# A change to a kernel

A Trainium2 kernel in raw Bass. Each change is traced through the code before it is run; then its result is given, and at the end why.

## The inputs

From the reference program:

~~~python
D_MODEL = 1024
BATCH = 1
SEQ = 1024
DEPTH = 1
CHUNK = 64
N_META = 16
BLOCK = 128
HEAD_DIM = 64
SWA_WINDOW = 128
SWA_WIN_CHUNKS = SWA_WINDOW // CHUNK
SWA_Q_HEADS = 8
SWA_KV_HEADS = 2
SWA_GROUP = SWA_Q_HEADS // SWA_KV_HEADS
SWA_WIDTH = SWA_Q_HEADS * HEAD_DIM
SWA_KV_WIDTH = SWA_KV_HEADS * HEAD_DIM
FOX_HEADS = 8
FOX_WIDTH = FOX_HEADS * HEAD_DIM
RMS_EPS = 1e-6
ATTN_SCALE = HEAD_DIM ** -0.5
NEG_INF = -1e30
IN_SPLITS = (SWA_WIDTH, SWA_KV_WIDTH, SWA_KV_WIDTH, SWA_WIDTH,
             FOX_WIDTH, FOX_WIDTH, FOX_WIDTH, FOX_WIDTH, FOX_HEADS,
             D_MODEL, D_MODEL)
D_IN = sum(IN_SPLITS)
kernel_name = "hybrid_swa_sink_fox_gated_block"
_drawn_inputs = setup_inputs
def setup_inputs(seed: int = 0) -> dict:
    key = jax.random.key(seed)
    ks = jax.random.split(key, 12)
    f32 = jnp.float32
    x = jax.random.normal(ks[0], (BATCH, SEQ, D_MODEL), f32)
    meta_tokens = jax.random.normal(ks[1], (N_META, D_MODEL), f32)
    g_pre = 1.0 + 0.1 * jax.random.normal(ks[2], (DEPTH, D_MODEL), f32)
    w_in = jax.random.normal(ks[3], (DEPTH, D_MODEL, D_IN), f32) * D_MODEL ** -0.5
    b_forget = 3.0 + 0.5 * jax.random.normal(ks[4], (DEPTH, FOX_HEADS), f32)
    b_gate = 0.1 * jax.random.normal(ks[5], (DEPTH, 2, D_MODEL), f32)
    sinks = 0.5 * jax.random.normal(ks[6], (DEPTH, SWA_KV_HEADS, SWA_GROUP), f32)
    w_up_swa = jax.random.normal(ks[7], (DEPTH, SWA_WIDTH, D_MODEL), f32) * SWA_WIDTH ** -0.5
    w_up_fox = jax.random.normal(ks[8], (DEPTH, FOX_WIDTH, D_MODEL), f32) * FOX_WIDTH ** -0.5
    w_out = jax.random.normal(ks[9], (DEPTH, D_MODEL, D_MODEL), f32) * D_MODEL ** -0.5
    g_post = 1.0 + 0.1 * jax.random.normal(ks[10], (DEPTH, D_MODEL), f32)
    return {"x": x, "meta_tokens": meta_tokens, "g_pre": g_pre, "w_in": w_in,
            "b_forget": b_forget, "b_gate": b_gate, "sinks": sinks,
            "w_up_swa": w_up_swa, "w_up_fox": w_up_fox, "w_out": w_out, "g_post": g_post}
def setup_inputs(seed=0):
    import zlib
    import numpy as np
    out = dict(_drawn_inputs(seed))
    spreads = {}
    factors = {}
    for name, (base, spread) in spreads.items():
        noise = np.random.default_rng([zlib.crc32(name.encode()), seed]).standard_normal(out[name].shape)
        drawn = base * np.exp(spread * noise) if base else spread * noise
        out[name] = __import__('jax').numpy.asarray(drawn.astype(out[name].dtype))
    for name, factor in factors.items():
        out[name] = (out[name] * factor).astype(out[name].dtype)
    return out
~~~

## The kernel

This version passes the check below. Parts that the changes do not touch are left out, as marked.

~~~python
from contextlib import ExitStack
import numpy as np
import concourse.bass as bass
from concourse import mybir
F32 = mybir.dt.float32
F32R = mybir.dt.float32r
BF16 = mybir.dt.bfloat16
ALU = mybir.AluOpType
ACT = mybir.ActivationFunctionType
P = 128
D_MODEL = 1024
SEQ = 1024
N_META = 16
LENGTH = SEQ + N_META
HEAD = 64
HEADS = 8
CHUNK = 64
KT = D_MODEL // P
HK = KT // 2
NQ = SEQ // P
NK = NQ + 1
BANK = 512
EPS = 1e-6
SCALE = HEAD ** -0.5
MASK = -1e30
BIG = 3e38
PAIRS = 4
W_SWA = N_META + CHUNK + P
F_LOW = 32
A_ROWS = N_META + CHUNK
HALF = N_META + BANK
COL_QA, COL_KA, COL_VA, COL_ZA = 0, 512, 640, 768
COL_QF, COL_KF, COL_VF, COL_ZF = 1280, 1792, 2304, 2816
COL_FF, COL_GA, COL_GF = 3328, 3336, 4360
TOKENS = [(0, N_META + 2 * P)] + [(N_META + 2 * P * x, 2 * P) for x in range(1, 4)]
PLAIN = [("f", 0), ("ks", 0), ("kf", 0), ("vs", 0), ("vf", 0), ("kf", 1), ("vf", 1), ("kf", 2), ("vf", 2), ("vf", 3),
         ("kf", 3)]
COUPLES = ([(("qf", x), ("qf", x + 1)) for x in (0, 2)] + [(("qs", x), ("qs", x + 1)) for x in (0, 2)]
           + [(("zs", x), ("zs", x + 1)) for x in (0, 2)] + [(("zf", x), ("zf", x + 1)) for x in (0, 2)]
           + [((b, x), (b, x + 1)) for b in ("ga", "gf") for x in (0, 2, 4, 6)])
N_COUPLES = len(COUPLES)
U_RING = 4
V_RING = 4
EARLY_CHUNKS = 12
POOL_GAINS = (3, 4, 6, 7, 8)
SLOTS_A = 4
OPS = 7
PRODUCT_BANKS = 6
SLOTS_B = 6
MAX_BANK, MAX_RING = 6, 2
MAX_START, MAX_PER_HEAD = 13, 11
S_BANKS, MS_BANKS, Y_BANKS, Y_SWA_BANK = (6, 7, 4), (0, 5), (1, 2), 3
S_RING = len(S_BANKS)
PT_RING = 6
PSWA_RING = 2
PROB_RING = 3
FIRST_SLOT = 2
REC_UNITS = ((4, 5, 6, 7, 8), (2, 3, 4, 5, 5))
SECOND_LOADS = ((2, "load_queries", 0), (3, "load_keys", 0), (4, "load_values", 0), (8, "load_z", 0),
                (9, "load_keys", 1), (10, "load_queries", 1), (11, "load_values", 1), (12, "load_z", 1))
NEXT_LOADS = ((1, "load_queries", None), (3, "load_keys", None), (5, "load_values", None), (6, "load_z", None))
UP_BANK = {(0, 0, 0): 6, (0, 0, 1): 7, (1, 0, 0): 4, (1, 0, 1): 3, (0, 1, 0): 1, (0, 1, 1): 0, (1, 1, 0): 5,
           (1, 1, 1): 2}
UP_SLOTS = 3
AGAIN_RING = 3
def steepness(hh):
    return 2.0 ** -hh
# ... lines 68 to 70 left out
    def chunk(e, c):
        kind, j = PLAIN[e]
        st = dict(kind="project", name=PLAIN[e], entry=e, c=c, t0=TOKENS[c][0], w=TOKENS[c][1], k=count["chunk"])
        count["chunk"] += 1
        return st
    def drain(ch):
        st = dict(kind="drain", ch=ch)
        if ch["name"][0] in ("ks", "kf"):
            st["use"] = count["stage"]
            count["stage"] += 2
            st["high"] = count["high"]
            count["high"] += 1
        else:
            count["plain"] += 1
            st["plain"] = count["plain"]
        return st
    def values(e):
        groups = []
        for x, tiles in enumerate((range(0, 4), range(4, 8), range(8, 9))):
            who = ("act", "dve")[count["group"] % 2]
            count[who] += 1
            groups.append(dict(g=count["group"], who=who, n=count[who], tiles=list(tiles), use=count["stage"]))
            count["group"] += 1
            count["stage"] += 1
        return dict(kind="values", entry=e, name=PLAIN[e], groups=groups)
# ... lines 96 to 100 left out
    last = []
# ... lines 102 to 119 left out
        last = now
# ... lines 121 to 157 left out
def products():
    out = []
    for p in range(N_COUPLES + 1):
        if p < N_COUPLES:
            out.append((p, "A11"))
        if p:
            out += [(p - 1, "S4"), (p - 1, "A22")]
        if p < N_COUPLES - 1:
            out += [(p, "S2"), (p, "S1"), (p, "A12"), (p, "S3")]
        elif p == N_COUPLES - 1:
            out += [(p, "A12"), (p, "S2"), (p, "S1"), (p, "S3")]
    return out
def maxima_steps():
    out, n = {}, 0
    for head in range(HEADS):
        start = MAX_START + MAX_PER_HEAD * head
        todo = [(t, x, c0, w, x == len(pieces_of(t)) - 1) for t in range(NQ) for x, (c0, w) in enumerate(pieces_of(t))]
        for y, (t, x, c0, w, last) in enumerate(todo):
            out.setdefault(start + y // 2, []).append(dict(head=head, t=t, x=x, c0=c0, w=w, last=last, n=n,
                                                           final=y == len(todo) - 1))
            n += 1
    return out, n
def pieces_of(t):
    n = t + 1
    k = -(-(N_META + P * n) // BANK)
    per = sorted(n // k + (1 if x < n % k else 0) for x in range(k))
    out, at = [], 0
    for x, c in enumerate(per):
        w = P * c + (N_META if x == 0 else 0)
        out.append((at, w))
        at += w
    return out
def key_tile(q, i):
    r0 = max(BANK * q, P * i - N_META if i else 0)
    w = BANK * (q + 1) - r0
    keys = min(P, LENGTH - P * i)
    shift = r0 - (P * i - N_META)
    masked = min(P - shift, w) if shift < P else 0
    return r0, w, keys, masked, shift
def attention_steps():
    steps = []
    def score(i):
        return item("score", i)
    def trans(i):
        return item("trans", i)
    def item(kind, i):
        return dict(kind=kind, i=i, j=i // NQ, t=i % NQ)
    ITEMS = PAIRS * NQ
# ... lines 206 to 212 left out
        first, last = i == 0, i == 4 * q + 4
# ... lines 214 to 274 left out
    for st in steps:
# ... lines 276 to 302 left out
def build(nc, x, meta_tokens, g_pre, w_in, b_forget, b_gate, sinks, w_up_swa, w_up_fox, w_out, g_post,
# ... lines 304 to 307 left out
    maxima, n_maxima = maxima_steps()
# ... lines 309 to 316 left out
    neg_c_dram = nc.dram_tensor("neg_c_dram", (HEADS, LENGTH), F32).ap()
    kd = nc.dram_tensor("k_dram", (PAIRS + 1, 2, P, LENGTH), F32).ap()
    qd = nc.dram_tensor("q_dram", (2 * PAIRS, 2, P, SEQ), F32).ap()
    vd = nc.dram_tensor("v_dram", (PAIRS + 1, LENGTH, P), F32).ap()
    zd = nc.dram_tensor("z_dram", (2 * PAIRS, P, SEQ), F32).ap()
    gd = nc.dram_tensor("g_dram", (2, KT, P, SEQ), F32).ap()
    max_dram = nc.dram_tensor("max_dram", (HEADS, NQ, P), F32).ap()
    windows = nc.dram_tensor("k_windows", (2, P, NQ, W_SWA), F32).ap()
    with ExitStack() as ctx:
        def sb(name, shape, dt=F32, on=ctx):
            return on.enter_context(nc.sbuf_tensor(name, shape, dt))
        def sem(name):
            return ctx.enter_context(nc.semaphore(name))
        PS = ctx.enter_context(nc.psum_tensor("PS", [P, 8, BANK], F32))
# ... lines 331 to 389 left out
        max_q = sb("max_q", [P, SEQ], F32R, on=ph1)
        max_k = sb("max_k", [P, LENGTH], F32R, on=ph1)
# ... lines 392 to 395 left out
        QA, QB, KA, KB, VF = [None] * 2, [None] * 2, [None] * 2, [None] * 2, [None] * 2
        def query_tiles(n):
            QA[n] = sb(f"QA{n}", [P, 2, SEQ], F32R, on=ph2)
            QB[n] = sb(f"QB{n}", [P, 2, SEQ], F32R, on=ph2)
        def key_tiles(n):
            KA[n] = sb(f"KA{n}", [P, 2, LENGTH], F32R, on=ph2)
            KB[n] = sb(f"KB{n}", [P, 2, LENGTH], F32R, on=ph2)
# ... lines 403 to 445 left out
        def up_tiles(n):
            up_hi[n] = sb(f"up_hi{n}", [P, KT, P], F32R, on=ph3)
            once = ExitStack()
            up_raw[n] = sb(f"up_raw{n}", [P, KT, P], on=once)
            once.close()
            up_lo[n] = sb(f"up_lo{n}", [P, KT, P], F32R, on=ph3)
# ... lines 452 to 459 left out
        ph3.close()
        ident_b = const[:, 0:P]
        causal = const[:, P:2 * P]
        alibi = const[:, 2 * P:]
        def sems(name, n):
            return [sem(f"{name}{i}") for i in range(n)]
        x_loaded = sems("x_loaded", NQ + 1)
        w_loaded = sems("w_loaded", 4)
        const_loaded = sem("const_loaded")
        bf_loaded = sem("bf_loaded")
        g_pre_loaded = sem("g_pre_loaded")
        ident_loaded = sem("ident_loaded")
        neg_c_stored = sem("neg_c_stored")
        staged_a = sems("staged_a", SLOTS_A)
        staged_b = sems("staged_b", SLOTS_B)
        windows_stored = sem("windows_stored")
        dve_chain = sem("dve_chain")
# ... lines 477 to 492 left out
        f_step = sem("f_step")
        f_back = sem("f_back")
        neg_c_ready = sem("neg_c_ready")
        transposed = sem("transposed")
        group_freed = {"act": sem("group_freed_act"), "dve": sem("group_freed_dve")}
        t_val_ready = sem("t_val_ready")
        t_hi_ready = sem("t_hi_ready")
        t_ready = sem("t_ready")
        sums_ready = sem("sums_ready")
        op_hi_ready = sem("op_hi_ready")
        op_ready = sem("op_ready")
        product_done = sem("product_done")
        e1_ready = sem("e1_ready")
        max_loaded = sem("max_loaded")
        max_c_loaded = sem("max_c_loaded")
        max_scored = sem("max_scored")
        max_reduced = sem("max_reduced")
        max_rounded = sem("max_rounded")
        max_turned = sem("max_turned")
        max_copied = sem("max_copied")
        max_stored = sem("max_stored")
        folded = sem("folded")
        consumed = sem("consumed")
        finished = sem("finished")
        halves_cleared = sem("halves_cleared")
        swa_loaded = sem("swa_loaded")
        v_swa_loaded = sem("v_swa_loaded")
        q_swa_loaded = sems("q_swa_loaded", 2)
        fox_first = sems("fox_first", 2)
        fox_loaded = sems("fox_loaded", PAIRS)
        halves_ready = sems("halves_ready", 2)
        z_loaded = sems("z_loaded", 2 * PAIRS)
        ms_filled = sem("ms_filled")
        ms_freed = {"dve": sem("ms_freed_dve"), "act": sem("ms_freed_act")}
# ... lines 527 to 541 left out
        y_split = sem("y_split")
        up_loaded = sems("up_loaded", UP_SLOTS)
        up_hi_ready = sem("up_hi_ready")
        up_ready = sem("up_ready")
        up_done = sem("up_done")
        tanh_loaded = sems("tanh_loaded", 4)
        gated = sem("gated")
        merged = sem("merged")
        m_hi_ready = sem("m_hi_ready")
        m_ready = sem("m_ready")
        wo_loaded = sems("wo_loaded", KT)
        wo_hi_ready = sem("wo_hi_ready")
        wo_ready = sem("wo_ready")
        g_post_loaded = sem("g_post_loaded")
        again_loaded = sems("again_loaded", NQ)
        out_done = sem("out_done")
        out_squared = sem("out_squared")
# ... lines 559 to 564 left out
        def raw_slot(e):
            return (e + 1) % 4
        def plain_slot(e):
            return (e + 1) % 3
        def w_source(slot, kind, j):
            if kind in ("qs", "zs"):
                base = COL_QA if kind == "qs" else COL_ZA
                return [(slot[:, :, g * HEAD:(g + 1) * HEAD],
                         w_v[:, :, base + (j + PAIRS * g) * HEAD:base + (j + PAIRS * g + 1) * HEAD])
                        for g in range(2)]
            if kind == "f":
                return [(slot[:, :, 0:F_LOW], w_v[:, :, COL_FF:COL_FF + F_LOW])]
            base = {"ks": COL_KA, "vs": COL_VA, "qf": COL_QF, "kf": COL_KF, "vf": COL_VF, "zf": COL_ZF,
                    "ga": COL_GA, "gf": COL_GF}[kind] + j * P
            return [(slot, w_v[:, :, base:base + P])]
# ... lines 580 to 589 left out
        for st in steps_a:
# ... lines 591 to 597 left out
        for st in steps_a:
# ... lines 599 to 606 left out
        KS_USES = 16
        def u_part(low, k, t0, w):
            if t0 + w <= HALF:
                return (uA_lo if low else uA_hi)[:, k, t0:t0 + w]
            if k < HK:
                return (uB1_lo if low else uB1_hi)[:, k, t0 - HALF:t0 - HALF + w]
            return (uB2_lo if low else uB2_hi)[:, k - HK, t0 - HALF:t0 - HALF + w]
        def u_group(low, n, half):
            if n <= 4:
                c0, r = (0, N_META) if n == 0 else (N_META + (n - 1) * P, P)
                return (uA_lo if low else uA_hi)[:, HK * half:HK * half + HK, c0:c0 + r]
            c0 = (n - 5) * P
            if half == 0:
                return (uB1_lo if low else uB1_hi)[:, :, c0:c0 + P]
            return (uB2_lo if low else uB2_hi)[:, :, c0:c0 + P]
        def bank4(bank, r):
            return PS[:, bank, :].rearrange("p (k t) -> p k t", k=4)[:, :, 0:r]
        def bank_of(k):
            return U_RING + k % 4
# ... lines 626 to 629 left out
        VALS, TS = 10, 4
        def u_operand(name):
            return {"A11": B11, "S2": [t_hi[1], t_lo[1]], "S1": [t_hi[0], t_lo[0]], "A12": B21,
                    "S3": [t_hi[2], t_lo[2]], "S4": B22, "A22": [t_hi[3], t_lo[3]]}[name]
        def product(p, name):
            return PS[:, at[p, name] % PRODUCT_BANKS, :]
        def op_source(p, name):
            if name[0] == "S":
                return s_sum[:, int(name[1]) - 1]
            slot = raw[:, 2 * (p % 2) + (0 if name[1] == "1" else 1)]
            return slot[:, 0:HK, :] if name[2] == "1" else slot[:, HK:KT, :]
        RESULT = {"A12": (0, 0), "S3": (1, 1), "S4": (0, 1), "A22": (1, 0)}
# ... lines 642 to 672 left out
        N_USES = n_use
        def product_freed(p, name):
            if name == "A11":
                return e1_ready, p + 1
            return folded, fold_n[p, {"S2": "U2", "S1": "U4", "S3": "U3"}.get(name, name)]
        def uses_b(n):
            return [n // SLOTS_B + (1 if s < n % SLOTS_B else 0) for s in range(SLOTS_B)]
        Q_USES = 4 * 4 * 2
        Z_USES = Q_USES + 4 * 4
        def freed_by(r):
            return (consumed, r["consumed"]) if r["kind"][0] == "g" else (finished, r["finished"])
        def q_column(kind, j):
            return q_scale[:, j:j + 1] if kind == "qs" else q_scale[:, PAIRS:PAIRS + 1]
        unit_of = {x: u for u, x in enumerate(units)}
        Q0, Q1 = slice(0, HEAD), slice(HEAD, P)
        PER = len(units) // PAIRS
        def ms_wait(engine, n):
            if n >= 2:
                who, v = ms_uses[n - 2]
                engine.wait_ge(ms_freed[who], v)
        fin_n = {}
        for st in steps_c:
            if st["kind"] == "fin":
                fin_n[st["j"], st["q"]] = len(fin_n) + 1
        Y_SPLITS = sum(1 for st in steps_c if st["kind"] == "split_y")
        SWA_SPLITS = 1 + max(st["n"] for st in steps_c if st["kind"] == "split_y" and st["s"] < PAIRS)
        FOX_LOADS, FIRST_LOADS = 12, 11
        MAX_LOADS = 4
        ITEMS = PAIRS * NQ
        CONST_LOADS = 4
        ALL_CLEARED = 17
        T_ORDER = (0, 2, 1, 3)
# ... lines 705 to 707 left out
        for st in steps_a:
# ... lines 709 to 721 left out
        for st in steps_c:
# ... lines 723 to 733 left out
        def stage_a_free(engine, n):
            if n >= SLOTS_A:
                engine.wait_ge(staged_a[n % SLOTS_A], 16 * (n // SLOTS_A))
        def stage_b_free(engine, n):
            if n >= SLOTS_B:
                engine.wait_ge(staged_b[n % SLOTS_B], 16 * (n // SLOTS_B))
        def stage_a_stored(engine, n):
            for s in range(SLOTS_A):
                engine.wait_ge(staged_a[s], 16 * sum(1 for x in range(n) if x % SLOTS_A == s))
        def stage_b_stored(engine, n):
            for s, v in enumerate(uses_b(n)):
                engine.wait_ge(staged_b[s], 16 * v)
        def prep_waits(engine, i):
            p, name = prods[i]
            if i < OPS - 1:
                engine.wait_ge(chunk_done, last_chunk[8 + i // 2] + 1)
            elif i >= OPS:
                engine.wait_ge(product_done, i - OPS + 1)
            if name[0] == "S":
                engine.wait_ge(sums_ready, 4 * p + {"S1": 1, "S2": 2, "S3": 3, "S4": 4}[name])
            else:
                engine.wait_ge(*couple_target[p, 0 if name[1] == "1" else 1])
        def store_halves(queue, n, who, before):
            for x in range(2):
                cols = slice(x * BANK, (x + 1) * BANK)
                queue.wait_ge(result_ready[who], before + x + 1)
                queue.dma_start(out_v[n][:, cols], result[:, n % 2, cols]).then_inc(out_stored[n % 2], 16)
        def natural(n):
            return PS[:, 2 * (n % 4):2 * (n % 4) + 2, :].rearrange("p a b -> p (a b)")
        def load_queries_fox(queue, j, done, t0, t1, ready=None):
# ... lines 764 to 772 left out
            for h, row in enumerate((HEAD, 0)):
                queue.dma_start(QB[n][row:row + 1, h, cols].bitcast(F32),
                                max_dram[2 * j + h, t0:t1].rearrange("(o t) q -> o (t q)", o=1)).then_inc(done, 16)
        def load_keys_fox(queue, j, done, c0, c1):
            n, cols = j % 2, slice(c0, c1)
            k_hi, k_lo = (kd[1 + j, x][:, cols] for x in range(2))
            for half, src in ((Q0, k_hi), (Q1, k_lo)):
                queue.dma_start(KA[n][half, :, cols].bitcast(F32),
                                src.rearrange("(g r) t -> r g t", g=2)).then_inc(done, 16)
            for h, half in enumerate((Q0, Q1)):
                queue.dma_start(KB[n][half, h, cols].bitcast(F32), k_hi[half]).then_inc(done, 16)
        def load_values(queue, j, done, i0, i1):
            n = j % 2
            queue.dma_start(VF[n][:, i0:min(i1, NQ), :], vd[1 + j, P * i0:min(P * i1, SEQ)].rearrange(
                "(i p) d -> p i d", p=P)).then_inc(done, 16)
            if i1 == NK:
                queue.dma_start(VF[n][0:N_META, NQ, :], vd[1 + j, SEQ:LENGTH]).then_inc(done, 16)
        @block.sync
        def _(sp):
            def load_const(dst, src):
                sp.dma_start(dst, src).then_inc(const_loaded, 16)
            def load_w(e):
                if e >= 4:
                    sp.wait_ge(w_ready, e - 3)
                kind, j = PLAIN[e]
                for dst, src in w_source(raw[:, raw_slot(e)], kind, j):
                    sp.dma_start(dst, src).then_inc(w_loaded[raw_slot(e)], 16)
            def load_couple(p):
                if p < 2:
                    sp.wait_ge(w_ready, 9 + 2 * p)
                else:
                    sp.wait_ge(op_ready, at[p - 2, "A22"] + 1)
                    sp.wait_ge(sums_ready, 4 * (p - 1))
                for x, (kind, j) in enumerate(COUPLES[p]):
                    s = 2 * (p % 2) + x
                    for dst, src in w_source(raw[:, s], kind, j):
                        sp.dma_start(dst, src).then_inc(w_loaded[s], 16)
            def load_x(n):
                if n == 0:
                    sp.dma_start(x_all[0:N_META, 0, :], meta_tokens).then_inc(x_loaded[0], 16)
                else:
                    sp.dma_start(x_all[:, n, :], x_v[n - 1]).then_inc(x_loaded[n], 16)
            def load_queries(j, half):
                cols = slice(half * BANK, (half + 1) * BANK)
                q_hi, q_lo = (qd[j, x].rearrange("(g r) t -> r g t", g=2)[:, :, cols] for x in range(2))
                sp.dma_start(QAs[Q0, :, cols].bitcast(F32), q_hi).then_inc(q_swa_loaded[half], 16)
                sp.dma_start(QAs[Q1, :, cols].bitcast(F32), q_hi).then_inc(q_swa_loaded[half], 16)
                sp.dma_start(QBs[Q0, :, cols].bitcast(F32), q_lo).then_inc(q_swa_loaded[half], 16)
            def load_maxima(head):
                if head:
                    sp.wait_ge(max_scored, n_maxima // HEADS * head)
                    sp.wait_ge(max_reduced, n_maxima // HEADS * head)
                else:
                    stage_b_stored(sp, 8)
                    sp.wait_ge(transposed, count_a["group"])
                if head == HEADS // 2:
                    stage_b_stored(sp, 16)
                j, half = head // 2, (Q0, Q1)[head % 2]
                for part in (Q0, Q1):
                    sp.dma_start(max_q[part].bitcast(F32), qd[PAIRS + j, 0][half]).then_inc(max_loaded, 16)
                for x, part in enumerate((Q0, Q1)):
                    sp.dma_start(max_k[part].bitcast(F32), kd[1 + j, x][half]).then_inc(max_loaded, 16)
                sp.dma_start(max_c[:, :], neg_c_dram[head:head + 1, :].to_broadcast([P, LENGTH])
                             ).then_inc(max_c_loaded, 16)
            def load_up(d):
                if d >= UP_SLOTS:
                    sp.wait_ge(up_done, max(up_number[d - UP_SLOTS, b, c] for b in range(2) for c in range(2)) + 1)
                cols = slice(d * P, (d + 1) * P)
                slot = up_raw[d % UP_SLOTS]
                for g in range(2):
                    sp.dma_start(slot[g * HEAD:(g + 1) * HEAD, 0:PAIRS, :],
                                 wus_v[g][:, :, cols]).then_inc(up_loaded[d % UP_SLOTS], 16)
                sp.dma_start(slot[:, PAIRS:KT, :], wuf_v[:, :, cols]).then_inc(up_loaded[d % UP_SLOTS], 16)
            def load_tanh(m):
                if m >= 4:
                    sp.wait_ge(m_ready, m - 3)
                d, c = m // 2, m % 2
                sp.dma_start(tanh_g[:, m % 4, :, :], gd[:, d, :, c * BANK:(c + 1) * BANK].rearrange("b p t -> p b t")
                             ).then_inc(tanh_loaded[m % 4], 16)
            with nc.allow_non_contiguous_dma(reason="small constants"):
# ... lines 853 to 863 left out
                load_const(const[:, :], const_in.bitcast(BF16)[:, 0:2 * P + W_SWA])
                load_const(sink[:, :], sinks.rearrange("o g h -> o (g h)").to_broadcast([P, HEADS]))
                for b in range(2):
                    load_const(half_bg[:, b, :], b_gate[0, b].rearrange("(k p) -> p k", p=P))
                load_w(3)
                for st in steps_a:
                    if st["kind"] == "split_w" and 1 <= st["entry"] < len(PLAIN) - 3:
                        load_w(st["entry"] + 3)
                    elif st["kind"] == "load_couple":
# ... lines 873 to 876 left out
                    elif st["kind"] == "drain" and "use" in st:
                        ch = st["ch"]
                        kind, j = ch["name"]
                        for x in range(2):
                            n = st["use"] + x
                            sp.wait_ge(low_ready, st["high"] + 1)
                            sp.dma_start(kd[0 if kind == "ks" else 1 + j, x][:, ch["t0"]:ch["t0"] + ch["w"]],
                                         stage_a[:, n % SLOTS_A, 0:ch["w"]].bitcast(F32)
                                         ).then_inc(staged_a[n % SLOTS_A], 16)
# ... lines 886 to 889 left out
                            n, tiles = g["use"], g["tiles"]
# ... lines 891 to 898 left out
                max_loads = {MAX_START - 3: 0}
                for head in range(1, HEADS):
                    max_loads[MAX_START + MAX_PER_HEAD * (head - 1) + 7] = head
                couples_at = {}
                for p in range(2, N_COUPLES):
                    couples_at.setdefault(max(0, at[p - 2, "A22"] - OPS + 1), []).append(p)
                for i, (p, name) in enumerate(prods):
                    if i in max_loads:
                        load_maxima(max_loads[i])
                    for x in couples_at.get(i, []):
                        load_couple(x)
                    if i == 12:
                        stage_a_stored(sp, count_a["stage"])
                        for x in range(2):
                            src = kd[0, x]
                            real = src[:, N_META:].rearrange("p (n w) -> p n w", n=NQ)
                            meta = src[:, 0:N_META].rearrange("p (o w) -> p o w", o=1).to_broadcast(
# ... lines 916 to 932 left out
                            sp.dma_start(q[0][:, cols], stage_b[:, s, :].bitcast(F32)).then_inc(staged_b[s], 16)
                            s = (r["use"] + 1) % SLOTS_B
                            dst = q[1][:, cols]
                        elif kind[0] == "z":
                            dst = zd[j + (0 if kind == "zs" else PAIRS)][:, cols]
                        else:
                            dst = gd[0 if kind == "ga" else 1, j][:, cols]
                        sp.dma_start(dst, stage_b[:, s, :].bitcast(F32)).then_inc(staged_b[s], 16)
                    if i - 1 in turns:
                        j = turns[i - 1]
                        sp.wait_ge(max_copied, j + 1)
                        sp.dma_start(max_dram[2 * j:2 * j + 2].rearrange("h t q -> (h t) q"),
                                     max_rows[:, j % 2, :]).then_inc(max_stored, 16)
                    if i == MAX_START + MAX_PER_HEAD * (HEADS - 1) + 7:
                        sp.wait_ge(max_reduced, n_maxima)
                        sp.wait_ge(max_scored, n_maxima)
                        sp.wait_ge(windows_stored, 16 * 8)
                        for x, rows_ in enumerate((Q0, Q1)):
                            sp.dma_start(kk_s[rows_].bitcast(F32), windows[x].rearrange(
                                "(g r) t w -> r g t w", g=2)).then_inc(swa_loaded, 16)
                    elif (p, name) == (N_COUPLES - 2, "S4"):
                        stage_b_stored(sp, Q_USES)
                        sp.wait_ge(op_ready, len(prods))
                        load_queries(0, 0)
                    elif (p, name) == (N_COUPLES - 1, "S2"):
                        sp.wait_ge(product_done, i + 1)
                        load_values(sp, 0, fox_first[0], 0, 5)
                    elif (p, name) == (N_COUPLES - 1, "S1"):
                        sp.wait_ge(product_done, i + 1)
                        sp.wait_ge(max_stored, 16 * PAIRS)
                        load_queries_fox(sp, 0, fox_first[0], 0, 4, (halves_ready[0], 2))
# ... lines 964 to 972 left out
                def load_z(j, slots):
                    for slot in slots:
                        sp.dma_start(y[:, slot, :], zd[slot]).then_inc(z_loaded[slot], 16)
                stage_b_stored(sp, N_USES)
                sp.wait_ge(product_done, len(prods))
                sp.wait_ge(consumed, consumed_n)
                sp.dma_start(y[:, 0, :], zd[0]).then_inc(z_loaded[0], 16)
# ... lines 980 to 982 left out
                for st in steps_c:
# ... lines 984 to 1010 left out
                    elif kind == "score" and st["t"] % 4 == 3 and st["j"] + 1 < PAIRS:
                        sp.wait_ge(ms_filled, st["ms"] + 1)
                        load_queries(st["j"] + 1, st["t"] // 4)
                sp.wait_ge(tile_done, 2 * len(units))
                sp.wait_ge(ms_filled, den_ms[2 * PAIRS - 2] + 1)
                load_tanh(0)
# ... lines 1017 to 1039 left out
            def prep_low(i):
                p, name = prods[i]
                pool.wait_ge(op_hi_ready, i + 1)
                nc.gpsimd.tensor_tensor(ops[:, i % OPS, 1], op_source(p, name), ops[:, i % OPS, 0].bitcast(F32),
                                        ALU.subtract).then_inc(op_ready, 1)
            def split_up(d, half):
                s, k = d % UP_SLOTS, slice(half * PAIRS, (half + 1) * PAIRS)
                pool.wait_ge(up_hi_ready, 2 * d + half + 1)
                nc.gpsimd.tensor_tensor(up_lo[s][:, k, :], up_raw[s][:, k, :], up_hi[s][:, k, :].bitcast(F32),
                                        ALU.subtract).then_inc(up_ready, 1)
# ... lines 1050 to 1131 left out
            def prep_high(i):
                p, name = prods[i]
                prep_waits(act, i)
                nc.scalar.activation(ops[:, i % OPS, 0], op_source(p, name), ACT.Copy).then_inc(op_hi_ready, 1)
            def split_up(d, half):
                s, k = d % UP_SLOTS, slice(half * PAIRS, (half + 1) * PAIRS)
                act.wait_ge(up_loaded[s], 48 * (d // UP_SLOTS + 1))
                nc.scalar.activation(up_hi[s][:, k, :], up_raw[s][:, k, :], ACT.Copy).then_inc(up_hi_ready, 1)
            def store(n):
                act.wait_ge(result_ready["pool"], n + 1)
                act.dma_start(out_v[n], result[:, n % 2, :]).then_inc(out_stored[n % 2], 16)
# ... lines 1143 to 1194 left out
                            n, w = g["use"], P * len(g["tiles"])
# ... lines 1196 to 1330 left out
        def _(dve):
            chain = [0]
            def link(ins):
                chain[0] += 1
                ins.then_inc(dve_chain, 1)
                dve.wait_ge(dve_chain, chain[0])
            def root(base, n):
                b, h, t = (stat[:, base + x, n:n + 1] for x in (1, 2, 3))
                link(nc.vector.reciprocal(t, h))
                link(nc.vector.scalar_tensor_tensor(out=t, in0=t, scalar=b, in1=h, op0=ALU.mult, op1=ALU.add))
                return nc.vector.reciprocal(t, t)
# ... lines 1342 to 1366 left out
            for st in steps_a:
# ... lines 1368 to 1423 left out
                            n, w = g["use"], P * len(g["tiles"])
# ... lines 1425 to 1451 left out
                elif kind == "t_val":
# ... lines 1453 to 1460 left out
                    if t == 3:
                        dve.wait_ge(t_val_ready, 3)
                    first, op, second, last = {
                        (0, 0): (B12[0], ALU.subtract, B11[0], False), (0, 1): (v, ALU.add, B12[1], False),
                        (0, 2): (v, ALU.subtract, B11[1], True),
                        (2, 0): (B22[0], ALU.subtract, B12[0], False), (2, 1): (v, ALU.add, B22[1], False),
                        (2, 2): (v, ALU.subtract, B12[1], True),
                        (1, 0): (t_val[2][:, :, :], ALU.add, B11[0], False), (1, 1): (v, ALU.add, B11[1], True),
                        (3, 0): (B21[0], ALU.subtract, t_val[1][:, :, :], False), (3, 1): (v, ALU.add, B21[1], True)}[t, x]
                    a, b = (z.bitcast(F32) if z.dtype == F32R else z for z in (first, second))
                    ins = nc.vector.tensor_tensor(v, a, b, op)
                    if last:
                        ins.then_inc(t_val_ready, 1)
                    else:
                        link(ins)
                elif kind == "t_lo":
                    t = st["t"]
                    dve.wait_ge(t_hi_ready, TS)
                    nc.vector.tensor_tensor(t_lo[t][:, :, :], t_val[t][:, :, :], t_hi[t][:, :, :].bitcast(F32),
                                            ALU.subtract).then_inc(t_ready, 1)
                elif kind == "sums":
                    for part in range(4):
                        weight_sums(st["p"], part)
            def reduce_maxima(i):
                for st in maxima.get(i, []):
                    head, t, x, w, n = st["head"], st["t"], st["x"], st["w"], st["n"]
                    j, g = head // 2, head % 2
                    if t == 0:
                        dve.wait_ge(max_c_loaded, 16 * (head + 1))
                        if j >= 2:
                            dve.wait_ge(max_rounded, j - 1)
                    dve.wait_ge(max_scored, n + 1)
                    if x:
                        dve.wait_ge(max_reduced, n)
                    elif n >= 2:
                        dve.wait_ge(max_reduced, n - 1)
                    dst = neg_max_fox[:, j % 2, g, t:t + 1] if st["last"] else piece_max[:, n % 3:n % 3 + 1]
                    nc.vector.tensor_tensor_reduce(junk[:, n % 2, 0:w], PS[:, MAX_BANK + n % MAX_RING, 0:w],
                                                   max_c[:, st["c0"]:st["c0"] + w], -1.0,
                                                   piece_max[:, (n - 1) % 3:(n - 1) % 3 + 1] if x else BIG,
                                                   ALU.add, ALU.min, dst).then_inc(max_reduced, 1)
                    if st["final"] and g:
                        dve.wait_ge(max_reduced, n + 1)
                        if j >= 2:
                            dve.wait_ge(max_turned, j - 1)
                        nc.vector.tensor_copy(neg_max_r[:, j % 2, :],
                                              neg_max_fox[:, j % 2].rearrange("p g t -> p (g t)")
                                              ).then_inc(max_rounded, 1)
            for part in range(4):
                weight_sums(1, part)
            for i, (p, name) in enumerate(prods):
                if p == N_COUPLES - 1 and name in ("S2", "S3"):
                    dve.wait_ge(product_done, i)
                    for h, part in ((0, Q1), (1, Q0)):
                        if name == "S3":
                            nc.vector.memset(QB[0][part, h, :].bitcast(F32), 0.0).then_inc(halves_ready[0], 1)
                        else:
                            nc.vector.memset(KB[0][part, h, :].bitcast(F32), 1.0).then_inc(halves_cleared, 1)
                elif (p, name) == (N_COUPLES - 1, "S1"):
                    dve.wait_ge(op_ready, len(prods))
                    nc.vector.memset(QBs[Q1].bitcast(F32), 0.0).then_inc(halves_cleared, 1)
                elif (p, name) == (N_COUPLES - 1, "S4"):
                    dve.wait_ge(product_done, i)
                    for h, part in ((0, Q1), (1, Q0)):
                        nc.vector.memset(QB[1][part, h, :].bitcast(F32), 0.0).then_inc(halves_ready[1], 1)
                if name == "S2":
# ... lines 1527 to 1533 left out
                elif name == "S3":
                    dve.wait_ge(folded, fold_n[p, "U2"])
                    dve.wait_ge(product_done, i + 1)
                    nc.vector.tensor_tensor(u3[:, :], u2[:, :], product(p, name), ALU.add).then_inc(folded, 1)
                r = results.get(i)
                if r:
                    if r["before"]:
# ... lines 1541 to 1574 left out
            for st in steps_c:
                kind = st["kind"]
                if kind == "load_values" and (st["j"], st["part"]) == (1, 0):
                    dve.wait_ge(product_done, len(prods))
                    for h, part in ((0, Q1), (1, Q0)):
                        nc.vector.memset(KB[1][part, h, :].bitcast(F32), 1.0).then_inc(halves_cleared, 1)
# ... lines 1581 to 1725 left out
        def _(pe):
            def three(dst, hi_w, lo_w, hi, lo, first, last):
                pe.matmul(dst, hi_w, hi, start=first, stop=False)
                pe.matmul(dst, hi_w, lo, start=False, stop=False)
                return pe.matmul(dst, lo_w, hi, start=False, stop=last)
            def free_bank_of(g):
                if g < V_RING:
                    pe.wait_ge(u_ready, 2 * NK)
                else:
                    pe.wait_ge(*group_owner[g - V_RING])
            pe.wait_ge(ident_loaded, 16)
            for st in steps_a:
# ... lines 1738 to 1773 left out
                elif kind == "values":
                    pe.wait_ge(*drained[last_chunk[st["entry"]]])
                    for g in st["groups"]:
                        free_bank_of(g["g"])
                        for x, i in enumerate(g["tiles"]):
                            r = min(P, LENGTH - P * i)
                            ins = pe.transpose(PS[0:r, g["g"] % V_RING, x * P:(x + 1) * P], v_t[:, P * i:P * i + r],
                                               ident[:, :])
                        ins.then_inc(transposed, 1)
                elif kind == "columns":
                    pe.wait_ge(neg_c_ready, 1)
                    free_bank_of(st["g"])
                    for i in range(NK):
                        r = min(P, LENGTH - P * i)
                        ins = pe.transpose(PS[0:r, st["g"] % V_RING, i * HEADS:(i + 1) * HEADS],
                                           neg_c_rows[:, P * i:P * i + r], ident[0:HEADS, 0:HEADS])
                    ins.then_inc(transposed, 1)
            def denominators(st):
                f, k = 2 * st["j"] + st["q"], st["ms"]
                for h in range(2):
                    pe.wait_ge(*acc_free[2 * unit_of[st["j"], st["q"], 4 * st["q"] + 4] + h])
                ms_wait(pe, k)
                for h in range(2):
                    ins = pe.matmul(PS[h * HEAD:(h + 1) * HEAD, MS_BANKS[k % 2], :], ones[:, :],
                                    acc[:, f % 2, h, :], start=True, stop=True)
                ins.then_inc(ms_filled, 1)
            for i, (p, name) in enumerate(prods):
# ... lines 1801 to 1806 left out
                elif i == 4:
                    pe.wait_ge(chunk_drained, count_a["plain"])
                    pe.wait_ge(low_ready, count_a["high"])
                elif i >= PRODUCT_BANKS:
                    pe.wait_ge(*product_freed(*prods[i - PRODUCT_BANKS]))
                hi, lo = u_operand(name)
                for k in range(HK):
                    ins = three(product(p, name), ops[:, i % OPS, 0, k, :], ops[:, i % OPS, 1, k, :], hi[:, k, :],
                                lo[:, k, :], k == 0, k == HK - 1)
                ins.then_inc(product_done, 1)
                if i in turns:
                    j = turns[i]
                    pe.wait_ge(max_rounded, j + 1)
                    pe.transpose(PS[0:2 * NQ, MAX_BANK, 0:P], neg_max_r[:, j % 2, :].bitcast(F32),
                                 ident[:, :]).then_inc(max_turned, 1)
                for st in maxima.get(i, []):
                    head, t, n, w, c0 = st["head"], st["t"], st["n"], st["w"], st["c0"]
                    if t == 0:
                        pe.wait_ge(max_loaded, 16 * MAX_LOADS * (head + 1))
                        if head and head % 2 == 0:
                            pe.wait_ge(max_copied, head // 2)
                    if n >= MAX_RING:
                        pe.wait_ge(max_reduced, n - MAX_RING + 1)
                    bank = PS[:, MAX_BANK + n % MAX_RING, :]
                    ins = pe.matmul(bank[:, 0:w], max_q[:, t * P:(t + 1) * P], max_k[:, c0:c0 + w], start=True,
                                    stop=not st["last"])
                    if st["last"]:
                        ins = pe.matmul(bank[:, w - P:w], ident_b, causal, start=False, stop=True)
                    ins.then_inc(max_scored, 1)
            for st in steps_c:
                kind = st["kind"]
                if kind == "score":
                    i, j, t, k = st["i"], st["j"], st["t"], st["ms"]
                    tok = slice(t * P, (t + 1) * P)
                    if i == 0:
                        pe.wait_ge(swa_loaded, 16 * 2)
                        pe.wait_ge(halves_cleared, 3)
                        pe.wait_ge(folded, n_fold)
                    pe.wait_ge(q_swa_loaded[t // 4], 48 * (j + 1))
                    ms_wait(pe, k)
                    bank = PS[:, MS_BANKS[k % 2], :]
                    for g in range(2):
                        dst = bank[:, g * W_SWA:(g + 1) * W_SWA]
                        pe.matmul(dst, QAs[:, g, tok], kk_s[:, g, t, :], start=True, stop=False)
                        ins = pe.matmul(dst, QBs[:, g, tok], kk_s[:, g, t, :], start=False, stop=True)
                    ins.then_inc(ms_filled, 1)
                elif kind == "tile":
# ... lines 1854 to 1857 left out
                    if u == 0:
                        pe.wait_ge(max_reduced, n_maxima)
                        pe.wait_ge(max_copied, PAIRS)
                        pe.wait_ge(folded, fold_n[N_COUPLES - 1, "A12"])
# ... lines 1862 to 1869 left out
                    for h in range(2):
                        x = 2 * u + h
                        dst = PS[0:keys, S_BANKS[x % S_RING], 0:w]
                        if x >= S_RING:
                            pe.wait_ge(fox_exp, x - S_RING + 1)
                        pe.matmul(dst, KA[n][:, h, kk], QA[n][:, h, tok], start=True, stop=False)
                        ins = pe.matmul(dst, KB[n][:, h, kk], QB[n][:, h, tok], start=False, stop=not masked)
                        if not masked:
                            ins.then_inc(tile_done, 1)
                    if masked:
                        for h in range(2):
                            pe.matmul(PS[0:keys, S_BANKS[(2 * u + h) % S_RING], 0:masked], causal[:, 0:keys],
                                      ident_b[:, shift:shift + masked], start=False, stop=True).then_inc(tile_done, 1)
                elif kind == "values":
                    j, q, i, u = st["j"], st["q"], st["i"], st["u"]
# ... lines 1885 to 1929 left out
            for st in steps_d:
                kind = st["kind"]
                if kind == "up":
# ... lines 1933 to 1938 left out
                    if d < 2:
                        pe.wait_ge(fox_exp, 2 * len(units))
                        pe.wait_ge(swa_y, ITEMS)
                        pe.wait_ge(y_split, (SWA_SPLITS, Y_SPLITS - 1 + c)[b])
# ... lines 1943 to 1975 left out
_INS = ["x", "meta_tokens", "g_pre", "w_in", "b_forget", "b_gate", "sinks", "w_up_swa", "w_up_fox", "w_out",
        "g_post"]
def constants():
    def bf16_bits(a):
        return (np.ascontiguousarray(a, np.float32).view(np.uint32) >> 16).astype(np.uint16)
# ... lines 1981 to 1983 left out
    causal = np.where(c <= a, 0.0, MASK)
# ... lines 1985 to 1995 left out
def kernel(**inputs):
# ... lines 1997 to 2002 left out
    for name, a in data.items():
        arrays[f"in_{name}_dram"] = a
        args.append(nc.dram_tensor(f"in_{name}_dram", a.shape, mybir.dt.from_np(a.dtype), kind="ExternalInput").ap())
    args.append(nc.dram_tensor("out_dram", (1, SEQ, D_MODEL), F32, kind="ExternalOutput").ap())
# ... lines 2007 to 2009 left out
~~~

## The check

Each version is built for the chip and then run in the instruction-level simulator with its race detector on. The run must end, and the outputs must be finite and agree with the reference within bounds. A version can fail by a data race, a semaphore race, a deadlock, NaN or inf, wrong values, a read of memory that it has not written, or a refusal by the build. The simulator fills memory that was never written with NaN and refuses most reads of bytes that still belong to an earlier tile.

## Change 1, to the kernel above

~~~diff
--- before.py
+++ after.py
@@ -830,8 +830,8 @@
                 j, half = head // 2, (Q0, Q1)[head % 2]
                 for part in (Q0, Q1):
                     sp.dma_start(max_q[part].bitcast(F32), qd[PAIRS + j, 0][half]).then_inc(max_loaded, 16)
-                for x, part in enumerate((Q0, Q1)):
-                    sp.dma_start(max_k[part].bitcast(F32), kd[1 + j, x][half]).then_inc(max_loaded, 16)
+                for part in (Q0, Q1):
+                    sp.dma_start(max_k[part].bitcast(F32), kd[1 + j, 0][half]).then_inc(max_loaded, 16)
                 sp.dma_start(max_c[:, :], neg_c_dram[head:head + 1, :].to_broadcast([P, LENGTH])
                              ).then_inc(max_c_loaded, 16)
             def load_up(d):
@@ -1819,20 +1819,25 @@
                     pe.wait_ge(max_rounded, j + 1)
                     pe.transpose(PS[0:2 * NQ, MAX_BANK, 0:P], neg_max_r[:, j % 2, :].bitcast(F32),
                                  ident[:, :]).then_inc(max_turned, 1)
-                for st in maxima.get(i, []):
+                pieces = maxima.get(i, [])
+                for y, st in enumerate(pieces):
                     head, t, n, w, c0 = st["head"], st["t"], st["n"], st["w"], st["c0"]
                     if t == 0:
                         pe.wait_ge(max_loaded, 16 * MAX_LOADS * (head + 1))
                         if head and head % 2 == 0:
                             pe.wait_ge(max_copied, head // 2)
-                    if n >= MAX_RING:
-                        pe.wait_ge(max_reduced, n - MAX_RING + 1)
-                    bank = PS[:, MAX_BANK + n % MAX_RING, :]
-                    ins = pe.matmul(bank[:, 0:w], max_q[:, t * P:(t + 1) * P], max_k[:, c0:c0 + w], start=True,
-                                    stop=not st["last"])
+                    if n >= MAX_RING and not y:
+                        pe.wait_ge(max_reduced, n - MAX_RING + len(pieces))
+                    part = (Q0, Q1)[n % 2]
+                    ins = pe.matmul(PS[:, MAX_BANK + n % MAX_RING, 0:w], max_q[part, t * P:(t + 1) * P],
+                                    max_k[part, c0:c0 + w], start=True, stop=not st["last"])
+                    if not st["last"]:
+                        ins.then_inc(max_scored, 1)
+                for st in pieces:
                     if st["last"]:
-                        ins = pe.matmul(bank[:, w - P:w], ident_b, causal, start=False, stop=True)
-                    ins.then_inc(max_scored, 1)
+                        w = st["w"]
+                        pe.matmul(PS[:, MAX_BANK + st["n"] % MAX_RING, w - P:w], ident_b, causal, start=False,
+                                  stop=True).then_inc(max_scored, 1)
             for st in steps_c:
                 kind = st["kind"]
                 if kind == "score":
~~~

### Trace

1. The hunks.
- `load_maxima`: the second `max_k` load changes from `kd[1 + j, x][half]` (x = 0, 1) to `kd[1 + j, 0][half]` in both halves. Buffers: `max_k`, `kd`. Semaphore: `max_loaded`.
- PE loop head: the list is named `pieces` and enumerated with `y`.
- PE wait: `max_reduced` is waited on only for `y == 0`, with value `n - MAX_RING + len(pieces)`.
- PE score matmul: operands become `max_q[part, ...]` and `max_k[part, ...]` with `part = (Q0, Q1)[n % 2]`. Banks are 6 and 7.
- PE increments: a piece that is not last increments `max_scored` at its score. Last pieces increment in a second loop, after their `ident_b, causal` matmul.

2. The loads. `for part in (Q0, Q1)` issues two `max_k` DMAs, and the `max_q` loop issues two more. Each adds 16, so a head adds 64. PE waits `16 * MAX_LOADS * (head + 1)` with `MAX_LOADS = 4`, which is 64 for head 0 and 512 for head 7. The count closes. All 128 partitions of `max_q` and `max_k` are still written under those names before that wait is met. The source plane `kd[1 + j, 0]` was already one of the two planes read, so it needs no new store; the waits before the loads are unchanged.

3. Do the values survive? The old contraction ran over 128 partitions: q_hi copied in both halves against k_hi and k_lo. The new one runs over 64: q_hi against k_hi. The k_lo term is dropped, not doubled. The result goes through `neg_max_fox` to `max_dram` and then into a row of `QB` by `load_queries_fox`. Its place there is that of a shift per query, and a common shift cancels in a normalized exponential. The dropped part is only the low-order residue of k. No large wrong value follows from this hunk.

4. Operand legality. For even n, both operands start at partition 0 with 64 rows; for odd n, both start at partition 64. The Trainium skill (TensorE, tile position) takes the row tile from where the SBUF operands start, and allows 0, 32, 64 and 96. Both operands of one matmul share their start. The output has 128 partitions, `w` is at most 512 floats, and it lies in one bank. Consecutive scores use different row tiles but also different banks, 6 and 7, so the hazard of two row tiles in one bank is not met by the pair. The mask matmul uses all 128 rows and follows in PE order, with the other score between.

5. Piece layout. `pieces_of(t)`: widths are 144, 272 and 400 for t = 0, 1, 2 (one piece each); 528, 656, 784 and 912 for t = 3 to 6 (two each); 1040 for t = 7 (three). That makes 3 + 8 + 3 = 14 pieces a head. `start + y // 2` gives 7 slots of exactly two pieces, so n is even at the first of each pair, for every head.

6. The changed `max_reduced` wait. With `len(pieces) == 2` it is `n - 2 + 2 = n`, before pieces n and n+1. At n = 2 the wait is for 2, so pieces 0 and 1 are reduced. At n = 56 it is 56; at the last pair, n = 110, it is 110. Both banks are free before either score overwrites them. Could this deadlock? DVE's reduction of piece n-1 needs `max_scored >= n`, and both increments of every earlier pair are issued before this wait. No cycle appears in these lines. Dropping the wait for `y == 1` is covered by the first wait.

7. The `max_scored` increments. DVE runs, in order of n, `dve.wait_ge(max_scored, n + 1)` and then reads `PS[:, MAX_BANK + n % MAX_RING, 0:w]`. The number n+1 stands for "piece n is complete" only if increments come in order of n. Which pieces are last? By y within a head: 0, 1, 2, 4, 6, 8, 10 and 13 are last; 3, 5, 7, 9, 11 and 12 are not.

8. Pair (0, 1): both are last. PE issues score 0, score 1, mask 0 with increment (value 1), mask 1 with increment (value 2). DVE's wait for 1 is met by mask 0. This pair closes.

9. Pair (2, 3): piece 2 is last, piece 3 is not. PE issues score 2 into bank 6 with `stop=False` and no increment. It then issues score 3 into bank 7 with `ins.then_inc(max_scored, 1)`, bringing the value to 3. Only then, in the second loop, comes mask 2 into bank 6, bringing it to 4.

DVE's wait for piece 2 is `max_scored >= 3`, which score 3 meets. DVE may therefore read columns 0:400 of bank 6 while mask 2 writes columns 272:400 of that bank. No printed wait of DVE orders that read after mask 2.

10. Could another edge order it? PE's next wait on `max_reduced`, at n = 4, stands after mask 2 and orders later PE writes after the read, not the mask before it. `if x: dve.wait_ge(max_reduced, n)` and its `elif` concern DVE's own chain. `product_done` for slot i is raised before the slot's maxima matmuls, so it does not cover mask 2; only `product_done` of a later slot would. The line that calls `reduce_maxima` is left out, so its exact place is not visible. The printed protocol rests on `max_scored` alone.

11. Middle and last trips. Pairs (4, 5), (6, 7), (8, 9) and (10, 11) have the same last/not-last shape, so the fault repeats five times a head, forty times in all. Pair (12, 13) is not-last then last: score 12 gives 13 and mask 13 gives 14, which is right. At head end the total is 14, so `load_maxima`'s `n_maxima // HEADS * head` and the final waits still count correctly.

12. What kind of fault? All `max_scored` increments come from PE in its program order, so the semaphore itself is ordered; the wait is simply met one instruction early. The conflict is the DVE read against the PE write in bank 6. The PSUM page of the Trainium skill says that simultaneous access by two engines to one bank and quadrant raises `PSUM_COLLISION` and that the reader mostly gets wrong data. Even without overlap in time, the read could miss the causal mask. That would give a finite shift that is too large, a lesser effect.

13. Ranking. The loads, the row halves, the bank reuse and the total counts hold. The swapped increment order leaves the DVE reduction of piece 2 of head 0 unordered with its mask matmul, and this is met first. The forecast is a data race in PSUM bank 6, reported before any value comparison. The remaining doubt is the unseen position of the `reduce_maxima` call.

Verdict before the run: it fails with a data race (chance of passing: 5 in 100).

### Result

The version failed with a data race.

~~~text
PsumBankConflict: PSUM bank conflict (core 0): DVE READ(PS) and the earlier PE WRITE(PS) both use PSUM bank 6, partitions 0-31, and nothing orders them: the earlier instruction is PE instruction #1337 and engine DVE is only synchronized with PE instructions through #1336.
Prior Instruction I-6918 :  PE Matmult out=[dt.float32@PS_set+3344:[[4096, 128], [1, 128]]] in=[dt.bfloat16@const_set+128:[[464, 128], [1, 128]], dt.bfloat16@const_set:[[464, 128], [1, 128]]] start_tensor_calc=False stop_tensor_calc=True tile_size=(128, 128) tile_position=(0, 0)  update:S[max_scored]++1
Current Instruction I-3580 : DVE TENSOR_TENSOR_REDUCE_ADD_MIN wait:S[max_reduced]>=1 out=[dt.bfloat16@junk_set:[[1024, 128], [1, 400]], dt.float32@neg_max_fox_set+2:[[32, 128], [1, 1]]] in=[dt.float32@PS_set+3072:[[4096, 128], [1, 400]], dt.float32@max_c_set:[[1040, 128], [1, 400]], 300000000000000000000000000000000000000, -1] isa_opcode=174 verify=True op_name=TENSOR_TENSOR_REDUCE_ADD_MIN rd1_en=True subdim=0 shape=CustomDveShape.TTSS imm2=0.0 row=1 perf_max=0 stateful=False 
~~~

## Trying a fix

Step 9 found this fault: the message's bank 6, output offset 3344 (column 272) and 400-column read match piece 2, whose mask is PE #1337. DVE reaches only #1336, score 3's early increment. The wait can cover the whole pair; keeping PE order preserves the adjacent scores.

~~~diff
--- before.py
+++ after.py
@@ -1490,5 +1490,5 @@
                         if j >= 2:
                             dve.wait_ge(max_rounded, j - 1)
-                    dve.wait_ge(max_scored, n + 1)
+                    dve.wait_ge(max_scored, n + 2 - n % 2)
                     if x:
                         dve.wait_ge(max_reduced, n)
~~~

Pieces 2 and 3 now wait for 4, which mask 2 supplies; every pair likewise waits for its even total. PE never waits for a reduction between the two scores of one pair, so no cycle arises, and the last wait is 112, the full count. The next pair increments only after both reductions. What remains is a hidden fault in the half-row scores or in the shifts without k_lo. Chance of passing: 88 in 100.

The patched version passed the check.

The run confirms that a DVE wait for the pair's even total closes the conflict; the values also pass without `k_lo`; the patched version was not run on a chip. The patch cures the fault and keeps the scores adjacent. It over-orders pairs (0, 1) and (12, 13): pieces 0 and 12 wait for their partner's mask too. Issuing mask 2 before score 3 would also serve, but gives up that adjacency.

## Why change 1 failed

A wait on a count protects a read only if the count cannot be met without an increment that is carried by the last write of what is read, or is ordered after that write. The kernel relies on this: DVE takes `max_scored >= n + 1` to mean that piece n is finished, but for piece 2 the increment that meets it comes from score 3, which precedes mask 2. Before the change, a last piece's mask carried its increment and preceded the next score, which protected the read. The fault could show on a chip too: overlapping access to one bank and quadrant raises `PSUM_COLLISION`, as step 12 says. This was not run on a chip.

The trace in hindsight. Step 9 decided it, with step 7's list of last pieces.

Step 4 is false in "with the other score between" for some pieces. Mask 13 follows score 13 directly, and between score 1 and mask 1 stands mask 0 and no score.

Step 10 left the place of the `reduce_maxima` call open; the message settles that nothing else orders the pair it names. Step 3's cancelling shift rested partly on left-out lines; the patched version keeps that load and passes the check.

To carry over. When increments on one counting semaphore are regrouped across interleaved pieces, list them in new issue order and check that the increment meeting each wait belongs to, or follows, the last write of the piece being read.
